# A change to a kernel

A Trainium2 kernel in raw Bass. Each change is traced through the code before it is run; then its result is given, and at the end why.

## The inputs

From the reference program:

~~~python
D_MODEL = 1024
BATCH = 1
SEQ = 256
DEPTH = 2
DEC_BATCH = 8
DEC_SEQ = 4
PAST_LEN = 2048
PAGE_SIZE = 128
N_META = 16
CONV_WIDTH = 31
D_CONV = D_MODEL
N_HEADS = D_MODEL // 64
QK_NOPE = 64
QK_ROPE = 32
V_HEAD = 64
KV_LORA = 4 * QK_NOPE
Q_LORA = D_MODEL // 2
ROPE_BASE = 10000.0
Q_BLOCK = 128
D_FF = 2816
N_EXPERTS = 8
TOP_K = 2
D_EXPERT = 7 * D_MODEL // 2
N_CONV_LAYERS = (DEPTH + 1) // 2
N_ATTN_LAYERS = DEPTH // 2
N_DENSE_LAYERS = (DEPTH + 1) // 2
N_MOE_LAYERS = DEPTH // 2
ALPHA = (2.0 * DEPTH) ** 0.25
BETA = (8.0 * DEPTH) ** -0.25
SM_SCALE = (QK_NOPE + QK_ROPE) ** -0.5
LN_EPS = 1e-5
RMS_EPS = 1e-6
kernel_name = 'conformer_mla_hybrid_decode_step'
~~~

The reference program's inputs, by name, type and shape:

~~~text
x_prompt: float32 [1, 256, 1024]
x_sample: float32 [8, 4, 1024]
state_conv: float32 [1, 8, 30, 1024]
cache_ckv: float32 [1, 160, 128, 256]
cache_krope: float32 [1, 160, 128, 32]
page_table: int32 [8, 16]
meta_tokens: float32 [16, 1024]
conv_w_in: float32 [1, 1024, 2048]
conv_b_in: float32 [1, 2048]
conv_w_dw: float32 [1, 31, 1024]
conv_b_dw: float32 [1, 1024]
conv_ln_g: float32 [1, 1024]
conv_ln_b: float32 [1, 1024]
conv_w_out: float32 [1, 1024, 1024]
mla_w_in: float32 [1, 1024, 800]
mla_g_q: float32 [1, 512]
mla_g_kv: float32 [1, 256]
mla_w_uq: float32 [1, 512, 16, 96]
mla_w_uk: float32 [1, 256, 16, 64]
mla_w_uv: float32 [1, 256, 16, 64]
mla_w_out: float32 [1, 16, 64, 1024]
ffn_w_gu: float32 [1, 1024, 5632]
ffn_w_down: float32 [1, 2816, 1024]
moe_w_router: float32 [1, 1024, 8]
moe_w_gu: float32 [1, 8, 1024, 7168]
moe_w_down: float32 [1, 8, 3584, 1024]
ln_g: float32 [2, 2, 1024]
ln_b: float32 [2, 2, 1024]
~~~

## The kernel

This version passes the check below. Parts that the changes do not touch are left out, as marked.

~~~python
from contextlib import ExitStack
import numpy as np
import concourse.bass as bass
from concourse import mybir
F32 = mybir.dt.float32
F32R = mybir.dt.float32r
I32 = mybir.dt.int32
ALU = mybir.AluOpType
ACT = mybir.ActivationFunctionType
AX = mybir.AxisListType.X
P = 128
D = 1024
DC = D // P
# ... lines 14 to 18 left out
PAGES = PAST // PAGE
# ... lines 20 to 26 left out
NEXP, DEXP = 8, 3584
# ... lines 28 to 34 left out
TAIL = T - TAIL0
# ... lines 36 to 42 left out
SLOTS = P
MAX_JOBS = 12
# ... lines 45 to 48 left out
RAW, SPLIT = 6, 3
UNIT = 2048
AHEAD = 2
U_CIN, U_COUT = 0, 8
U_GU = U_COUT + 4
U_DOWN = U_GU + FC
# ... lines 55 to 62 left out
assert U_MOE % 6 == 4 and MAX_JOBS * SLOTS > 2 * T
# ... lines 64 to 76 left out
assert len(ORDER) == JOB_UNITS
# ... lines 78 to 84 left out
HALF = SLOTS // 2
SMALL_AFTER = (2, 2, 1, 2, 2, 1, 2)
FIRST_JOBS = 4
# ... lines 88 to 90 left out
def first_jobs_schedule():
# ... lines 92 to 95 left out
    assert not left_h and not left_s
    seq = []
    def add(pattern, stages):
# ... lines 99 to 102 left out
        assert not any(left.values())
    for n, (x, d) in enumerate(phases[:-1]):
        before = phases[n - 1] if n else None
# ... lines 106 to 121 left out
assert len(FIRST_UNITS) == FIRST_JOBS * JOB_UNITS
# ... lines 123 to 139 left out
SWITCH = len(FIRST_UNITS) - RAW
# ... lines 141 to 143 left out
ROWS = {"A": HALF, "B": HALF, "C": HALF // 2, "H": HALF // 2}
# ... lines 145 to 147 left out
PLACES = SLOTS + PLAIN
assert PLACES % HALF == 0
LEAST_OUT = PLACES + (NEXP - FIRST_JOBS) * SLOTS
# ... lines 151 to 153 left out
assert SWITCH % RAW == 0 and JOB_UNITS % RAW == 0 and SPLIT_FIRST % F_SPLIT == 0
# ... lines 155 to 157 left out
assert VEC_ROWS <= P
# ... lines 159 to 166 left out
def build(nc, x_prompt, x_sample, state_conv, cache_ckv, cache_krope, page_table, meta_tokens,
# ... lines 168 to 173 left out
    base = -(-nc.sbuf_base // 64) * 64
    limit = nc.sbuf_usable_end
    def place(name, off, shape, dt=F32):
        size = int(np.prod(shape[1:])) * 4
        assert base + off + size <= limit, (name, off, size)
        return nc.alloc_sbuf_tensor_at(name, shape, dt, offset=base + off)
    def sem(name):
        return ctx.enter_context(nc.semaphore(name))
    class Region:
        def __init__(self, start, end):
            self.at, self.end = start, end
        def __call__(self, name, shape, dt=F32):
            t = place(name, self.at, shape, dt)
            self.at += int(np.prod(shape[1:])) * 4
            self.at = -(-self.at // 32) * 32
            assert self.at <= self.end, (name, self.at, self.end)
            return t
    KB = 1024
    ACTV = T * DC * 4
    raw = place("raw", 0, [P, RAW, UNIT])
    w_hi = place("w_hi", 48 * KB, [P, SPLIT, UNIT], F32R)
    w_lo = place("w_lo", 72 * KB, [P, SPLIT, UNIT], F32R)
    raw_more = [place("raw6", 64 * KB, [P, UNIT]), place("raw7", 88 * KB, [P, UNIT])]
    A0 = 96 * KB
    xres = place("xres", A0, [P, DC, T])
    x_hi = place("x_hi", A0 + ACTV, [P, DC, T], F32R)
    x_lo = place("x_lo", A0 + 2 * ACTV, [P, DC, T], F32R)
    work = place("work", A0 + 3 * ACTV, [P, DC, T])
    sq = place("sq", A0 + 4 * ACTV, [P, DC, T])
    Z0 = A0 + 5 * ACTV
    LIM = limit - base
    cst = Region(Z0, LIM)
    ident = cst("ident", [P, P])
    ones = cst("ones", [P, P])
    before = cst("before", [P, P])
# ... lines 209 to 217 left out
    Z = cst.at
    vrow = place("vrow", A0 + 4 * ACTV, [P, P])
    ln_rows = place("ln_rows", A0 + ACTV, [P, DC, T])
    ln_delta, ln_dsq = ln_rows[:, DC - 1], ln_rows[:, DC - 2]
    sq0 = place("sq0", A0 + 2 * ACTV, [P, DC, T])
    cv = Region(Z, LIM)
    gate = cv("gate", [P, 2, T])
    htmp = cv("htmp", [P, 2, T])
    gu_end = cv.at
    u_p = cv("u_p", [P, DC, HIST + T_P])
    u_s = cv("u_s", [P, DC, DEC_B, HIST + DEC_T])
    xtok = cv("xtok", [P, 3, D])
    hist_at = cv.at
    hist = cv("hist", [P, 2, D])
    u_new = cv("u_new", [P, DC, T_S])
    edge = xtok
    u4_at = cv.at
    u4 = [cv("u4_0", [P, SHIFTS, U4]), place("u4_1", hist_at, [P, SHIFTS, U4])]
    tap_w = cv("tap_w", [P, 2, SHIFTS, TAP_STEPS, GROUP])
    w4 = cv("w4", [P, SHIFTS, DC, TAP_STEPS])
    ident4 = cv("ident4", [P, GROUP])
    prod = xtok[:].rearrange("p a n -> p (a n)")[:, 0:T_S * TAPS].rearrange("p (s t k) -> p s t k", s=DEC_B, t=DEC_T)
    tap_rows = place("tap_rows", u4_at, [TAPS, D])
    ff = Region(gu_end, LIM)
    h_hi = ff("h_hi", [P, FC, T], F32R)
    h_lo = ff("h_lo", [P, FC, T], F32R)
    at_ = Region(Z, LIM)
# ... lines 245 to 247 left out
    causal_t_at = at_.at
# ... lines 249 to 255 left out
    qrT_at = at_.at
    qrT = at_("qrT", [P, HEADS // 4, T])
    wukT_at = at_.at
    wukT = at_("wukT", [P, HEADS // 2, LORA])
    cq_at = at_.at
# ... lines 261 to 267 left out
    cq = Region(cq_at, LIM)
# ... lines 269 to 271 left out
    rms_kv = place("rms_kv", A0 + 3 * ACTV + 8 * KB, [P, T])[:]
    wuk = kt[:].rearrange("p a b r -> p (a b r)").rearrange("p (c n) -> p c n", c=RC)
    pa = Region(A0 + 3 * ACTV, Z0)
# ... lines 275 to 278 left out
    sc = place("sc", 48 * KB + third, [P, 2, 2, 3 * P])
    pT = place("pT", 72 * KB + third, [P, 2, 2, 3 * P])
    kvn = [place("kvn0", A0 + ACTV, [P, PAGES, LORA]), place("kvn1", (U_MOUT + 4) % RAW * UNIT * 4, [P, PAGES, LORA]),
           place("kvn2", A0 + 3 * ACTV, [P, PAGES, LORA])]
    assert U_MOUT % RAW == 0
    krn = [place("krn0", A0 + ACTV + PAGES * LORA * 4, [P, PAGES, ROPE]),
           place("krn1", A0 + 3 * ACTV + PAGES * LORA * 4, [P, PAGES, ROPE])]
# ... lines 286 to 294 left out
    kT = place("kT", 48 * KB, [P, 4, RC, 4 * P])
    sp_ = Region(64 * KB, 72 * KB)
    p_s = sp_("p_s", [P, 2, 4 * P])
    p_t = sp_("p_t", [P, 2 * 4, P])
    sm = Region(88 * KB, 96 * KB)
# ... lines 300 to 302 left out
    sm = Region(94 * KB, 96 * KB)
# ... lines 304 to 312 left out
    mo = Region(Z, LIM)
    xt = mo("xt", [P, 3, D])
    acc = mo("acc", [P, 3, D])
    w_rt = mo("w_rt", [P, DC, NEXP])
    lt8 = mo("lt8", [P, NEXP, NEXP])
    cmp_ = mo("cmp_", [P, MAX_JOBS, NEXP])
# ... lines 319 to 338 left out
    jobf = mo("jobf", [P, MAX_JOBS + 2])
    jobi = mo("jobi", [P, MAX_JOBS + 2], I32)
    slot_i = mo("slot_i", [P, 2, 2, 3], I32)
    xt_hi = place("xt_hi", mo.at, [P, 3, D], F32R)
# ... lines 343 to 345 left out
    xt_lo = place("xt_lo", mo.at, [P, 3, D], F32R)
# ... lines 347 to 350 left out
    me = Region(A0 + ACTV, Z0)
# ... lines 352 to 354 left out
    picks = place("picks", me.at, [P, 3, PLACES], F32R)
    hh = me("hh", [P, WIDE])
    xrow = me("xrow", [P, D])
    y_row = me("y_row", [P, D])
    gbc = me("gbc", [P, D])
    bbc = me("bbc", [P, D])
    sqt = place("sqt", A0, [P, D])
    gx = Region(A0 + ACTV + 24 * KB, Z0)
# ... lines 363 to 366 left out
    lgT = sg[0:NEXP, 512:512 + T]
    GATHER_HI, GATHER_LO = (4, 6, 2), (5, 7, 3)
    COMB_BANKS = (0, 2, 6)
    ADD_AFTER = {12: (0,), 19: (1,), 25: (2,), JOB_UNITS - 2: (3, 4, 5)}
    y_s = {x: xt[:, i % 3, 512 * (i // 3):512 * (i // 3) + D // TILES[x]] for i, x in enumerate(FIRST_ROWS)}
    stat = place("stat", A0 + 4 * KB, [P, 3, 4])
    lastw = place("lastw", A0 + 4352, [P, 12, 3])
# ... lines 374 to 380 stand in the diff
    ps = ctx.enter_context(nc.psum_tensor("ps", [P, 8, 512], F32))
    HALF_MEAN = 2.0 / D
    ln_m0 = [rstd[:], gate[:, 0], ln_rows[:, DC - 3], xt[:, 0, 0:T]]
    ln_sq_of = [sq0, sq, sq, sq]
    ln_banks = [(4, 5), (6, 7), (6, 7), (6, 7)]
    def ln_base(n):
        return 0 if n == 0 else DC + 2 + 4 * (n - 1)
# ... lines 388 to 398 left out
    raw_ready = [sem(f"raw_ready{i}") for i in range(RAW)]
    raw_more_ready = [sem(f"raw_ready{i}") for i in range(RAW, F_RAW)]
# ... lines 401 to 410 left out
    ln_ready = sem("ln_ready")
# ... lines 412 to 424 left out
    attc = sem("attc")
# ... lines 426 to 432 left out
    u4_ready = [sem(f"u4_ready{b}") for b in range(2)]
    u4_more = [sem(f"u4_more{b}") for b in range(2)]
    tap_w_ready = sem("tap_w_ready")
    tap_w_used = sem("tap_w_used")
# ... lines 437 to 460 left out
    table_ready = sem("table_ready")
    m_g, m_gh, m_gl, m_sg, m_h, m_hT, m_hTc, m_hTl, m_yc = [
        sem("mo_" + n) for n in ("rows_turned", "g_hi", "g_lo", "silu", "h", "h_t", "hT_hi", "hT_lo", "y_copied")]
    f_gt, f_gh, f_gl, f_sm, f_sp, f_hm, f_hp, f_t, f_th, f_tl, f_ts, f_fl = [
        sem("first_" + n) for n in ("rows_turned", "g_hi", "g_lo", "silu", "silu_s", "h", "h_s",
                                    "h_t", "hT_hi", "hT_lo", "hT_s", "flushed")]
    ranked = sem("ranked")
# ... lines 468 to 473 stand in the diff
    rows_ld = sem("rows_ld")
    y_back = sem("y_back")
    slot_made = sem("slot_made")
    last_pe = sem("last_pe")
    last_act = sem("last_act")
    last_dve = sem("last_dve")
    fin_out = sem("fin_out")
# ... lines 481 to 492 left out
    def slot(u, n):
        return raw[:, u % RAW, 0:n]
# ... lines 495 to 503 left out
    def unit_loads(u):
        if u < U_COUT:
            return pair_unit(u, w_in, P * u, D)
        if u < U_GU:
            return block_unit(u, w_o, 0, 8, 256 * (u - U_COUT))
        if u < U_DOWN:
            return pair_unit(u, f_gu, P * (u - U_GU), FF)
# ... lines 511 to 528 left out
    def raw_target(u):
        return 32 * (u // RAW + 1)
    def moe_slot_base(s):
        return 32 * len([u for u in range(U_MOE) if u % RAW == s])
    def moe_raw_target(k, j):
        u = U_MOE + k
        first = (u % RAW - U_MOE) % RAW
        in_first = 16 * len([q for q in range(SWITCH) if q % F_RAW == u % RAW])
        return moe_slot_base(u % RAW) + in_first + 16 * ((k - first) // RAW + 1) + j * (16 * JOB_UNITS // RAW)
# ... lines 538 to 564 left out
    def tail_values(to, i):
        a, q = divmod(i, 2)
        rows = slice(VH * a, VH * a + VH)
        return to[rows, q:DC:2, TAIL0:T], ps[rows, q + 4 * a, 0:4 * TAIL].rearrange("p (i t) -> p i t", t=TAIL)
# ... lines 569 to 583 left out
    def raw_place(k):
        return k % F_RAW if k < SWITCH else (U_MOE + k) % RAW
    def last_in_place(k):
        return max([q for q in range(k) if raw_place(q) == raw_place(k)], default=None)
    def first_raw(k):
        i = raw_place(k)
        return raw[:, i] if i < RAW else raw_more[i - RAW][:]
    def first_ready(k):
        i = raw_place(k)
        return raw_ready[i] if i < RAW else raw_more_ready[i - RAW]
    def first_raw_wait(engine, k):
# ... lines 595 to 597 left out
        else:
            engine.wait_ge(first_ready(k), (moe_slot_base(i) if i < RAW else 0) + 16 * (k // F_RAW + 1))
# ... lines 600 to 611 left out
    def tap_row(m):
        return w_dw[:, m, 0:TAPS].unsqueeze(1).unsqueeze(1).broadcast_to([P, DEC_B, DEC_T, TAPS])
    HALF_PAGES = PAGES // 2
    def page_numbers(engine, s, i):
        at = s * PAGES + HALF_PAGES * i
        _, numbers = nc.values_load_multi_w_load_instructions(pages[0:1, at:at + HALF_PAGES], [engine.engine], min_val=0,
                                                              max_val=cache_ckv.shape[1] - 1)
# ... lines 619 to 627 left out
    def shift_rows(engine, m, shifts, ready):
        engine.wait_ge(group_free, m + 1)
        if m >= 2:
            engine.wait_ge(tap_w_used, m - 1)
        for s in shifts:
            for g in range(SHIFTS):
                n = min(U4, U4_READ - s)
                engine.dma_start(u4[m % 2][GROUP * s:GROUP * s + GROUP, g, 0:n], u_p[GROUP * g:GROUP * g + GROUP, m, s:s + n]
                                 ).then_inc(ready[m % 2], 16)
    @block.sync
    def _(sp):
        sp.dma_start(xtok[N_META:P, 0], x_prompt[0, 0:P - N_META]).then_inc(x_ld, 16)
        sp.dma_start(xtok[:, 1], x_prompt[0, P - N_META:2 * P - N_META]).then_inc(x_ld, 16)
        def load(u):
            if u >= RAW:
                sp.wait_ge(lo_done, u - RAW + 1)
            for o, i in unit_loads(u):
                sp.dma_start(o, i).then_inc(raw_ready[u % RAW], 16)
        sp.wait_ge(x_ld, 5 * 16)
        load(0)
        load(1)
# ... lines 649 to 660 stand in the diff
                u = U_GU + r
                sp.wait_ge(lo_done, it * 6 + (u - RAW + 1))
                v = slot(u, UNIT).rearrange("p (c a n) -> p c a n", c=8, a=2)
                for a in range(2):
                    sp.dma_start(v[:, :, a, :], gu_v[:, :, a, bass.ds(it * 6 + r, 1), :].rearrange("p c j n -> p c (j n)")
                                 ).then_inc(raw_ready[u % RAW], 16)
        for u in range(U_GU + 18, U_MOE):
            load(u)
# ... lines 669 to 703 left out
        def fetch_unit(to, src, ready):
            sp.dma_start(to.rearrange("p (c n) -> p c n", n=512 if src.shape[-1] == 512 else WIDE), src).then_inc(ready, 16)
# ... lines 706 to 710 left out
        for k, (kind, x, s, part) in enumerate(FIRST_UNITS):
            if k == 0:
                sp.wait_ge(lo_done, U_MOE)
            if k >= RAW:
                wait_place_free(sp, k)
            fetch_unit(first_raw(k), downs[x](s, part, x == "H") if kind == "down" else gates[x](kind, s, part, x == "H"), first_ready(k))
            if k == RAW + 4:
                sp.wait_ge(rows_sent, 6 * 16)
                sp.dma_start(xrow[:], rows_in[PLACES:PLACES + SLOTS]).then_inc(rows_ld, 16)
        sp.wait_ge(table_ready, 1)
        n_jobs = sp.value_load(jobi[0:1, MAX_JOBS:MAX_JOBS + 1], min_val=NEXP - FIRST_JOBS, max_val=MAX_JOBS - FIRST_JOBS)
        def fetch_job(j, at, next_rows, after_first=False):
            e = sp.value_load(jobi[0:1, at], min_val=0, max_val=NEXP - 1)
            gate, down = gate_src(e), down_src(e)
            for k, (kind, s, part) in enumerate(ORDER):
                u = U_MOE + k
                if after_first and k < RAW:
                    wait_place_free(sp, len(FIRST_UNITS) + k)
                else:
                    sp.wait_ge(lo_done, j * JOB_UNITS + (SPLIT_FIRST + u - RAW + 1))
                fetch_unit(slot(u, UNIT), down(s, part) if kind == "down" else gate(kind, s, part), raw_ready[u % RAW])
                if k == RAW + 2:
                    sp.wait_ge(m_g, j + 1)
                    sp.dma_start(xrow[:], rows_in[next_rows]).then_inc(rows_ld, 16)
        fetch_job(0, slice(0, 1), slice(PLACES + SLOTS, PLACES + 2 * SLOTS), after_first=True)
        with sp.Fori(1, n_jobs) as j:
# ... lines 737 to 745 left out
    def _(pool):
# ... lines 747 to 751 left out
        nc.gpsimd.memset(zrow[:], 0.0).then_inc(zrow_made, 1)
        nc.gpsimd.memset(eps[:, 1:2], RMS_EPS).then_inc(consts_made, 1)
        pool.wait_ge(consts_made, 6)
        nc.gpsimd.affine_select(out=ident[:], in_=ident[:], compare_op=ALU.is_equal, fill=0.0, base=0,
                                pattern=[[-1, P]], channel_multiplier=1).then_inc(consts_made, 1)
        nc.gpsimd.affine_select(out=before[:], in_=before[:], compare_op=ALU.is_gt, fill=0.0, base=0,
# ... lines 758 to 763 stand in the diff
        nc.gpsimd.memset(causal_s[:], 0.0).then_inc(attc, 1)
        pool.wait_ge(attc, 3)
        nc.gpsimd.affine_select(out=causal, in_=causal, compare_op=ALU.is_ge, fill=NEG, base=0,
                                pattern=[[-1, P]], channel_multiplier=1).then_inc(attc, 1)
        nc.gpsimd.iota(row_i[:], pattern=[[0, 1]], base=0, channel_multiplier=1).then_inc(attc, 1)
        nc.gpsimd.iota(key_f[:], pattern=[[1, QT]], base=0, channel_multiplier=0,
# ... lines 770 to 795 left out
        nc.gpsimd.iota(jobf[:], pattern=[[1, MAX_JOBS + 2]], base=0, channel_multiplier=0,
# ... lines 797 to 800 left out
            nc.gpsimd.memset(pick[:, i:i + 1], float(r)).then_inc(rt_const, 1)
        pool.wait_ge(ln_scaled, DC * 4)
        nc.gpsimd.iota(place_no, pattern=[[1, PLACES]], base=0, channel_multiplier=0,
                       allow_small_or_imprecise_dtypes=True).then_inc(rt_const, 1)
        pool.wait_ge(rt_const, 6 + FIRST_JOBS)
        nc.gpsimd.affine_select(out=lt8[:], in_=lt8[:], compare_op=ALU.is_gt, fill=0.0, base=0,
                                pattern=[[1, NEXP], [-1, NEXP]], channel_multiplier=0).then_inc(rt_const, 1)
# ... lines 808 to 814 stand in the diff
                pool.indirect_dma_start(out=rows_in, out_offset=bass.IndirectOffsetOnAxis(ap=slot_i[0:n, 0, o, b:b + 1], axis=0),
                                        in_=xt[0:n, b], in_offset=None).then_inc(rows_sent, 16)
        for x in FLUSHED:
            pool.wait_ge(f_fl, FLUSHED[x] + 1)
            r0, n, w = SLOTS + FIRST_ROW[x], ROWS[x], D // TILES[x]
            for a in range(TILES[x]):
                pool.dma_start(rows_out[r0:r0 + n, w * a:w * a + w], y_s[x][n * a:n * a + n]).then_inc(f_st, 16)
# ... lines 822 to 825 left out
        for b, (t0, n) in enumerate(TB):
            for o in range(2):
                pool.indirect_dma_start(out=y_tok[2 * b + o][0:n], out_offset=None, in_=rows_out,
# ... lines 829 to 831 left out
    def _(act):
# ... lines 833 to 848 left out
        def split(u, it=None, late=False):
# ... lines 850 to 852 left out
            act.wait_ge(raw_ready[u % RAW], raw_target(u) + (0 if it is None else it * 32))
            if u >= SPLIT:
                act.wait_ge(unit_used, extra + (u - SPLIT + 1))
            todo = split_copies(u, w_hi[:, u % SPLIT], raw[:, u % RAW])
            for o, i in todo:
                last = nc.scalar.activation(o, i, ACT.Copy)
            last.then_inc(hi_done, 1)
        for c in range(DC):
            act.wait_ge(xpose, c + 1)
            if c % 2 == 0:
                nc.scalar.activation(xres[:, c], ps[:, 4 + c % 4, 0:T], ACT.Copy)
            nc.scalar.activation(x_hi[:, c], ps[:, 4 + c % 4, 0:T], ACT.Copy).then_inc(xin_raw, 1)
# ... lines 865 to 878 stand in the diff
            split(U_CIN + m + AHEAD)
            act.wait_ge(unit_used, U_CIN + m + 1)
            if m >= 2:
# ... lines 882 to 891 stand in the diff
                nc.scalar.activation(ln_sq_of[n][:, c], work[:, c], ACT.Square).then_inc(ln_sq, 1)
        def root(n):
            squares(n, (DC - 2, DC - 1))
            act.wait_ge(ln_ready, ln_base(n + 1))
            nc.scalar.activation(rstd[:], rstd[:], ACT.Sqrt, bias=eps[:, 0:1]).then_inc(ln_std, 1)
        def layer_norm(n, out, func, g, b):
            root(n)
            for c in range(DC):
                act.wait_ge(ln_scaled, DC * n + c + 1)
# ... lines 901 to 907 stand in the diff
            if i == 1:
                act.wait_ge(edge_copied, 1)
                act.dma_start(new_conv_p[0, 0], edge[HALF:HALF + HIST, 0]).then_inc(edge_out, 16)
                for s_ in range(DEC_B):
                    act.dma_start(new_conv_s[0, s_, HIST - DEC_T:HIST], edge[DEC_T * s_:DEC_T * s_ + DEC_T, 1]).then_inc(edge_out, 16)
        squares(1, range(DC - 2))
        layer_norm(1, xres, ACT.Identity, lambda c: lng[:, 0, c:c + 1], lambda c: lnb[:, 0, c:c + 1])
        def gate_silu(r, it=0):
            if isinstance(it, int):
                split(U_GU + 6 * it + r + AHEAD)
            else:
                split(U_GU + r + AHEAD, it)
            act.wait_ge(unit_used, it * 6 + (U_GU + r + 1))
# ... lines 921 to 923 left out
            for r in range(6):
                gate_silu(r, it)
        for r in range(FC - 18):
            gate_silu(r, 3)
        for i in range(12):
            if i == 9:
                squares(2, range(DC - 2))
# ... lines 931 to 936 stand in the diff
        for i in range(3):
            split(U_MIN + i + AHEAD)
        act.wait_ge(group_free, G_MIN + 2)
        nc.scalar.activation(sq[:, 0:4], cq_f[:], ACT.Square).then_inc(mla_act, 1)
        split(U_MIN + 3 + AHEAD)
        act.wait_ge(mla_pe, 1)
        nc.scalar.activation(rstd[:], ps[:, 6, 0:T], ACT.Sqrt, scale=1.0 / QLORA, bias=eps[:, 1:2]).then_inc(rms_rt, 1)
# ... lines 944 to 1046 left out
        for i in range(4):
            at, of = tail_values(x_hi, i)
            nc.scalar.activation(at, of, ACT.Copy).then_inc(ln_hi, 1)
# ... lines 1050 to 1058 left out
        for i in range(6):
            b, hf = divmod(i, 2)
            n = TB[b][1]
            act.wait_ge(rt_pe, ROWS_TURNED[i])
            nc.scalar.activation(xt_hi[0:n, b, 512 * hf:512 * hf + 512], ps[0:n, ROW_BANKS[i], :], ACT.Copy)
            nc.scalar.activation(xt[0:n, b, 512 * hf:512 * hf + 512], ps[0:n, ROW_BANKS[i], :], ACT.Copy).then_inc(rt_act, 1)
        act.wait_ge(rt_dve, 1)
# ... lines 1066 to 1072 stand in the diff
        def rows_upper(n, bank):
            act.wait_ge(m_g, n)
            nc.scalar.activation(g_hi[:], ps[:, bank:bank + 2, :].rearrange("p b (c s) -> p (b c) s", s=SLOTS), ACT.Copy).then_inc(m_gh, 1)
        def split_moe(k, j):
            u = U_MOE + k
            act.wait_ge(raw_ready[u % RAW], moe_raw_target(RAW + k, j))
            act.wait_ge(unit_used, j * JOB_UNITS + (FIRST_JOBS * JOB_UNITS + u - SPLIT + 1))
            nc.scalar.activation(w_hi[:, u % SPLIT], raw[:, u % RAW], ACT.Copy).then_inc(hi_done, 1)
# ... lines 1081 to 1096 left out
        for k in range(len(FIRST_UNITS) + 1):
            e = k - 1
            if k == TABLE_AT:
                act.wait_ge(table_ready, 1)
                n_jobs = act.value_load(jobi[0:1, MAX_JOBS:MAX_JOBS + 1], min_val=NEXP - FIRST_JOBS, max_val=MAX_JOBS - FIRST_JOBS)
                last_job = act.value_load(jobi[0:1, MAX_JOBS + 1:MAX_JOBS + 2], min_val=NEXP - FIRST_JOBS - 1, max_val=MAX_JOBS - FIRST_JOBS - 1)
# ... lines 1103 to 1116 left out
            if e in LAST_DOWNS:
# ... lines 1118 to 1122 left out
                nc.scalar.activation(y_s[x], ps[:, 6 if x == "H" else 7, 0:D // TILES[x]], ACT.Copy).then_inc(f_fl, 1)
# ... lines 1124 to 1137 left out
        def job(j, last=False):
            for k in range(JOB_UNITS):
# ... lines 1140 to 1150 left out
                if k - 1 in TURN_AFTER:
                    s = TURN_AFTER[k - 1]
                    act.wait_ge(m_hT, j * STEPS + (s + 1))
                    to, of = turned(s)
                    nc.scalar.activation(hT_hi[:, to], of, ACT.Copy).then_inc(m_hTc, 1)
                if k - 1 == NEXT_AFTER and not last:
                    rows_upper(j + 2, 6)
                if k - 1 == NEXT_AFTER and last:
                    act.wait_ge(last_pe, 1)
                    nc.scalar.activation(comb[:], ps[:, 6, 0:3 * P], ACT.Copy).then_inc(last_act, 1)
        with act.Fori(0, last_job) as j:
            job(j)
        act.dma_start(gbc[:], ln_g[1, 1:2].broadcast_to([P, D])).then_inc(fin_ld, 16)
# ... lines 1164 to 1170 stand in the diff
            nc.scalar.activation(sqt[0:n], acc[0:n, b], ACT.Copy, accum_out=stat[0:n, b, 0:1]).then_inc(fin_a, 1)
            act.wait_ge(fin_a, 4 * b + 1)
            nc.scalar.activation(stat[0:n, b, 1:2], stat[0:n, b, 0:1], ACT.Copy, scale=-1.0 / D).then_inc(fin_a, 1)
            act.wait_ge(fin_a, 4 * b + 2)
            nc.scalar.activation(sqt[0:n], acc[0:n, b], ACT.Square, bias=stat[0:n, b, 1:2], accum_out=stat[0:n, b, 2:3]).then_inc(fin_a, 1)
            act.wait_ge(fin_a, 4 * b + 3)
            nc.scalar.activation(stat[0:n, b, 3:4], stat[0:n, b, 2:3], ACT.Sqrt, scale=1.0 / D, bias=eps[0:n, 0:1]).then_inc(fin_a, 1)
        act.wait_ge(stores, STORES * 16)
    @block.vector
    def _(v):
# ... lines 1181 to 1190 left out
        def split(u, it=None, late=False):
# ... lines 1192 to 1194 left out
            his = [o for o, _ in split_copies(u, w_hi[:, u % SPLIT], raw[:, u % RAW])]
            los = split_copies(u, w_lo[:, u % SPLIT], raw[:, u % RAW])
# ... lines 1197 to 1227 left out
        def add_taps(m):
            wp = work[:, m, 0:T_P]
            chain(V.tensor_tensor(prod, windows(m), tap_row(m), ALU.mult))
            chain(V.reduce_sum(work[:, m, T_P:T], prod.rearrange("p s t k -> p (s t) k"), AX))
            V.tensor_scalar(work[:, m, T_P:T], work[:, m, T_P:T], b_dw[:, m:m + 1], None, ALU.add)
            v.wait_ge(tap_w_used, m + 1)
            V.tensor_scalar(wp, ps[:, 6 + m % 2, 0:T_P], b_dw[:, m:m + 1], None, ALU.add).then_inc(ln_ready, 1)
# ... lines 1235 to 1240 left out
        for m in range(8):
# ... lines 1242 to 1244 left out
            V.scalar_tensor_tensor(out=u_p[:, m, HIST:], in0=a[:, 0:T_P], scalar=b_in[:, m:m + 1],
                                   in1=gate[:, m % 2, 0:T_P], op0=ALU.add, op1=ALU.mult)
            last = V.scalar_tensor_tensor(out=u_s[:, m, :, HIST:], in0=a[:, T_P:T].rearrange("p (s t) -> p s t", s=DEC_B),
                                          scalar=b_in[:, m:m + 1],
                                          in1=gate[:, m % 2, T_P:T].rearrange("p (s t) -> p s t", s=DEC_B),
                                          op0=ALU.add, op1=ALU.mult)
# ... lines 1251 to 1265 stand in the diff
        distance(0, (DC - 2, DC - 1))
        V.tensor_copy(u_new[:].rearrange("p c (s t) -> p c s t", s=DEC_B), u_s[:, :, :, HIST:]).then_inc(ln_ready, 1)
        def layer_norm(n, out, split_x=True):
            mean_at, var_at = ln_banks[n]
            at = {}
            def center(c):
                mark(V.tensor_tensor(work[:, c], work[:, c], ln_delta, ALU.subtract))
                at[c] = n_own[0]
            v.wait_ge(ln_mean, 2 * n + 2)
            chain(V.tensor_scalar(ln_delta, ps[:, mean_at, 0:T], 1.0 / D, None, ALU.mult))
# ... lines 1276 to 1280 left out
            V.scalar_tensor_tensor(out=rstd[:], in0=ps[:, var_at, 0:T], scalar=1.0 / D, in1=ln_dsq,
                                   op0=ALU.mult, op1=ALU.subtract).then_inc(ln_ready, 1)
# ... lines 1283 to 1285 left out
            for c in range(DC + 1):
                if c < DC:
                    v.wait_ge(dve, at[c])
# ... lines 1289 to 1294 left out
        def norm_sums(n, i):
            if i == 0:
                mark(V.tensor_tensor(rstd[:], work[:, 0], work[:, 1], ALU.add))
            elif i == 1:
                settle()
                chain(V.tensor_tensor(rstd[:], rstd[:], work[:, 2], ALU.add))
                V.tensor_tensor(rstd[:], rstd[:], work[:, 3], ALU.add).then_inc(ln_ready, 1)
            elif i == 2:
# ... lines 1303 to 1305 left out
                V.tensor_tensor(rstd[:], work[:, 4], work[:, 5], ALU.add).then_inc(ln_ready, 1)
# ... lines 1307 to 1310 left out
                V.tensor_tensor(sq[:, 0], sq[:, 0], sq[:, 2], ALU.add).then_inc(ln_ready, 1)
# ... lines 1312 to 1319 left out
        for i in range(4):
            split(U_COUT + i + AHEAD)
            if i == 0:
                v.wait_ge(edge_ready, 1)
                V.tensor_copy(edge[HALF:HALF + HIST, 0].rearrange("p (b n) -> p b n", b=2), ps[HALF:HALF + HIST, 6:8, :])
# ... lines 1325 to 1331 left out
        def ffn_h(r, it=0):
            if isinstance(it, int):
                split(U_GU + 6 * it + r + AHEAD)
            else:
                split(U_GU + r + AHEAD, it)
# ... lines 1337 to 1385 left out
        V.tensor_tensor(ckvT[:], ckvT[:], rms_kv.unsqueeze(1).broadcast_to([P, RC, T]), ALU.mult).then_inc(mla_dve, 1)
# ... lines 1387 to 1400 left out
        def maxima_of(j):
# ... lines 1402 to 1404 left out
            if j < PAIRS:
                blocks = ps[:, b0:b0 + 2, 0:3 * P].rearrange("p a (b k) -> p a b k", k=P)
                masked = blocks[:, :, 0:3:2]
                chain(V.tensor_tensor(masked, masked, causal.unsqueeze(1).unsqueeze(1).broadcast_to([P, 2, 2, P]), ALU.add))
                chain(V.reduce_max(top, blocks, AX))
                chain(V.tensor_tensor(top[:, :, 1], top[:, :, 1], top[:, :, 2], ALU.max))
            else:
                masked = ps[:, b0:b0 + 2, 2 * P:T_P]
                chain(V.tensor_tensor(masked, masked, causal_t[:].unsqueeze(1).broadcast_to([P, 2, QT]), ALU.add))
                chain(V.reduce_max(top[:, :, 0], ps[:, b0:b0 + 2, 0:T_P], AX))
            V.tensor_scalar(neg, top, -SM_SCALE, None, ALU.mult).then_inc(p_sm, 1)
        def norm(j):
# ... lines 1417 to 1419 left out
            if j < PAIRS:
# ... lines 1421 to 1423 left out
                V.tensor_tensor(blocks, blocks, inv.unsqueeze(3).broadcast_to([P, 2, 3, P]), ALU.mult).then_inc(p_nm, 1)
            else:
                chain(V.reciprocal(inv[:, :, 0], total[:, :, 0]))
                row = sc[:, b, :, 0:T_P]
                V.tensor_tensor(row, row, inv[:, :, 0:1].broadcast_to([P, 2, T_P]), ALU.mult).then_inc(p_nm, 1)
# ... lines 1429 to 1565 left out
        for i in range(4):
            v.wait_ge(ln_hi, DC * 3 + 4 + i + 1)
            at, of = tail_values(x_lo, i)
            V.tensor_tensor(at, of, tail_values(x_hi, i)[0].bitcast(F32), ALU.subtract).then_inc(x_split, 1)
# ... lines 1570 to 1592 left out
        one = lg[:].unsqueeze(3).broadcast_to(every)
        other = lg[:].unsqueeze(2).broadcast_to(every)
        mark(V.tensor_tensor(gt8[:], other, one, ALU.is_gt))
        chain(V.tensor_tensor(eq8[:], other, one, ALU.is_equal))
        chain(V.tensor_tensor(eq8[:], eq8[:], lt8[:].unsqueeze(1).broadcast_to(every), ALU.mult))
# ... lines 1598 to 1615 left out
        chain(V.tensor_tensor(cmp2[:], key.unsqueeze(1).broadcast_to(square), key.unsqueeze(2).broadcast_to(square), ALU.is_gt))
        chain(V.reduce_sum(rank_e, cmp2[:], AX))
        mark(V.tensor_tensor(picked[:], rank_e.unsqueeze(1).broadcast_to(by_first), pick[:].unsqueeze(2).broadcast_to(by_first), ALU.is_equal))
        mark(V.tensor_scalar(heavy, rank_e, 0.0, None, ALU.is_equal))
        chain(V.tensor_scalar(light, rank_e, float(NEXP - len(SMALL)), None, ALU.is_ge))
        mark(V.tensor_tensor(picked[:], picked[:], eidx[:].unsqueeze(1).broadcast_to(by_first), ALU.mult))
        chain(V.scalar_tensor_tensor(out=fewer, in0=light, scalar=-float(HALF / ROWS["H"]), in1=heavy, op0=ALU.mult, op1=ALU.add))
# ... lines 1623 to 1631 left out
        mark(V.scalar_tensor_tensor(out=first_row, in0=heavy, scalar=FIRST_ROW["H"] / HALF, in1=first_row, op0=ALU.mult, op1=ALU.add))
        chain(V.scalar_tensor_tensor(out=key, in0=plain, scalar=float(4 * T), in1=limit_, op0=ALU.mult, op1=ALU.add))
        chain(V.tensor_tensor(jobs[:], jobs[:], plain, ALU.add))
        chain(V.tensor_tensor(cmp2[:], jobs[:].unsqueeze(1).broadcast_to(square), lt8[:], ALU.mult))
# ... lines 1636 to 1640 left out
        mark(V.tensor_tensor(keyt[:], position, key.unsqueeze(1).broadcast_to(tokens), ALU.is_ge))
        chain(V.scalar_tensor_tensor(out=first_row, in0=first_row, scalar=float(HALF), in1=dyn, op0=ALU.mult, op1=ALU.add))
        chain(V.tensor_tensor(shift, shift, first_row, ALU.subtract))
        chain(V.tensor_tensor(keyt[:], keyt[:], shift.unsqueeze(1).broadcast_to(tokens), ALU.mult))
        chain(V.tensor_tensor(keyt[:], keyt[:], first_row.unsqueeze(1).broadcast_to(tokens), ALU.add))
        chain(V.tensor_tensor(keyt[:], keyt[:], position, ALU.add))
        chain(V.tensor_tensor(place_ab[:], one_ab[:], keyt[:].unsqueeze(1).broadcast_to([P, 2, 3, NEXP]), ALU.mult))
# ... lines 1648 to 1655 left out
        def job_table():
            chain(V.tensor_tensor(cmp_[:], jobf[:, 0:MAX_JOBS].unsqueeze(2).broadcast_to([P, MAX_JOBS, NEXP]),
                                  starts[:].unsqueeze(1).broadcast_to([P, MAX_JOBS, NEXP]), ALU.is_ge))
            chain(V.reduce_sum(jobf[:, 0:MAX_JOBS], cmp_[:], AX))
            chain(V.tensor_scalar(jobf[:, 0:MAX_JOBS], jobf[:, 0:MAX_JOBS], -1.0, None, ALU.add))
            chain(V.reduce_sum(jobf[:, MAX_JOBS:MAX_JOBS + 1], jobs[:], AX))
            chain(V.tensor_scalar(jobf[:, MAX_JOBS + 1:MAX_JOBS + 2], jobf[:, MAX_JOBS:MAX_JOBS + 1], -1.0, None, ALU.add))
# ... lines 1663 to 1678 left out
        def split_moe(k, j):
            u = U_MOE + k
            v.wait_ge(hi_done, j * JOB_UNITS + (SPLIT_FIRST + u + 1))
            V.tensor_tensor(w_lo[:, u % SPLIT], raw[:, u % RAW], w_hi[:, u % SPLIT].bitcast(F32), ALU.subtract).then_inc(lo_done, 1)
# ... lines 1683 to 1692 left out
        for k in range(len(FIRST_UNITS) + 1):
# ... lines 1694 to 1698 left out
            if k == TABLE_AT:
                v.wait_ge(table_ready, 1)
                n_jobs = v.value_load(jobi[0:1, MAX_JOBS:MAX_JOBS + 1], min_val=NEXP - FIRST_JOBS, max_val=MAX_JOBS - FIRST_JOBS)
                last_job = v.value_load(jobi[0:1, MAX_JOBS + 1:MAX_JOBS + 2], min_val=NEXP - FIRST_JOBS - 1, max_val=MAX_JOBS - FIRST_JOBS - 1)
# ... lines 1703 to 1724 left out
        def last_places():
            chain(V.tensor_scalar(minus_row[:, 0:1], jobf[:, MAX_JOBS:MAX_JOBS + 1], -float(SLOTS), -float(PLACES), ALU.mult, ALU.add))
# ... lines 1727 to 1742 left out
            chain(V.scalar_tensor_tensor(out=a, in0=y_tok[i][0:n], scalar=first_w[0:n, o, b:b + 1], in1=a, op0=ALU.mult, op1=ALU.add))
        def job(j, last=False):
            for k in range(JOB_UNITS):
                if not last or k + AHEAD < JOB_UNITS:
                    split_moe(k + AHEAD, j)
                if last and k == 2:
                    last_places()
# ... lines 1750 to 1756 stand in the diff
                        add_row(i)
                if k - 1 in HID_AFTER:
                    s = HID_AFTER[k - 1]
                    n = HALVES[s]
                    v.wait_ge(m_sg, j * STEPS + (s + 1))
                    v.wait_ge(unit_used, j * JOB_UNITS + (FIRST_JOBS * JOB_UNITS + U_MOE + k))
                    V.tensor_tensor(hh[:, 0:512 * n], sg[:, 0:512 * n], ps[:, 2:2 + n, :].rearrange("p b n -> p (b n)"), ALU.mult
                                    ).then_inc(m_h, 1)
                if k - 1 in TURN_AFTER:
                    s = TURN_AFTER[k - 1]
                    v.wait_ge(m_hTc, j * STEPS + (s + 1))
                    to, of = turned(s)
                    V.tensor_tensor(hT_lo[:, to], of, hT_hi[:, to].bitcast(F32), ALU.subtract).then_inc(m_hTl, 1)
                if k - 1 == NEXT_AFTER and not last:
                    rows_lower(j + 2, 6)
        with v.Fori(0, last_job) as j:
# ... lines 1773 to 1779 stand in the diff
            n = TB[b][1]
            bank = COMB_BANKS[b]
            v.wait_ge(last_pe, 2 + b + 1)
            V.tensor_tensor(acc[0:n, b], acc[0:n, b], ps[0:n, bank:bank + 2, :].rearrange("p b n -> p (b n)"), ALU.add).then_inc(fin_v, 1)
        def center_last(b):
            n = TB[b][1]
# ... lines 1786 to 1804 left out
    def _(pe):
# ... lines 1806 to 1829 left out
        def warm(n):
            for _ in range(n):
                nc.tensor.matmul(ps[:, 0, :], ones[:], ones[:].unsqueeze(1).broadcast_to([P, 4, P]), start=True, stop=True, skip_group_check=True)
# ... lines 1833 to 1857 left out
        def idle(n, bank):
            for _ in range(n):
                nc.tensor.matmul(ps[:, bank, :], idle_w[:], idle_w[:].unsqueeze(1).broadcast_to([P, 4, P]), start=True, stop=True,
                                 skip_group_check=True)
        def turn_history():
            pe.wait_ge(hist_ld, 32)
            hb = 4 * HIST
            for c in range(DC):
                for b in range(2):
                    at = 2 * hb * (c % 2) + hb * b
                    m = nc.tensor.transpose(ps[:, 4 + c // 2, at:at + hb], hist[0:hb, b, P * c:P * c + P], ident[0:hb, 0:hb])
                if c % 2:
                    m.then_inc(hist_turned, 1)
        def taps(m):
            pe.wait_ge(group_free, m + 1)
            if m < 2:
                pe.wait_ge(hist_copied, m + 3)
            else:
                pe.wait_ge(ln_ready, m - 1)
            pe.wait_ge(tap_w_ready, m + 1)
            last_part = SHIFTS if m == DC - 1 else 0
            pe.wait_ge(u4_ready[m % 2], 16 * (2 * SHIFTS * (m // 2 + 1) + last_part))
            pe.wait_ge(u4_more[m % 2], 16 * (2 * SHIFTS * (m // 2 + 1) - last_part))
            for k in range(TAP_STEPS):
                for g in range(SHIFTS):
                    last = nc.tensor.matmul(ps[GROUP * g:GROUP * g + GROUP, 6 + m % 2, 0:T_P], tap_w[:, m % 2, g, k],
                                            u4[m % 2][:, g, SHIFTS * k:SHIFTS * k + T_P], start=k == 0, stop=k == TAP_STEPS - 1,
                                            skip_group_check=True)
            last.then_inc(tap_w_used, 1)
        for m_ in range(8):
            if m_ == 1:
                pe.wait_ge(vec_ready, 1)
                pe.wait_ge(taps_ready, 1)
            if m_ == 2:
                pe.wait_ge(hist_copied, 2)
# ... lines 1893 to 1904 stand in the diff
                m = nc.tensor.matmul(ps[:, bank, 0:T], ones[:], src(c), start=c == 0, stop=c == chunks - 1)
            if signal is not None:
                m.then_inc(signal, 1)
        def shift_and_spread(n, before):
            mean_at, var_at = ln_banks[n]
            for bank, src, first in before:
                sum_up(bank, src, first, False)
# ... lines 1912 to 1919 left out
        def product_and_norm(n, g0, product):
            mean_at, var_at = ln_banks[n]
            for i in range(4):
                product(i)
                if i == 2:
                    if n == 1:
                        pe.wait_ge(edge_copied, 1)
                    pe.wait_ge(ln_ready, ln_base(n) + 1)
                    sum_up(mean_at, rstd[:], True, True).then_inc(ln_mean, 1)
            pe.wait_ge(ln_ready, ln_base(n) + 3)
# ... lines 1930 to 1937 left out
        pe.wait_ge(ln_ready, DC + 1)
        for c in range(DC):
            cs = slice(P * (c % 4), P * (c % 4) + P)
            nc.tensor.matmul(ps[HALF:HALF + HIST, 6 + c // 4, cs], u_p[:, c, T_P:T_P + HIST], ident[:], start=True, stop=True,
# ... lines 1942 to 1949 left out
        with pe.Fori(0, 3) as it:
            for r in range(6):
                linear(U_GU + r, G_GU + r, 8, pairs, *X, it=it, chunks=DC if r == 0 else None)
        for j in range(18, FC):
            linear(U_GU + j, G_GU + j, 8, pairs, *X)
# ... lines 1955 to 2023 left out
        def tail_latents():
            for h in range(HEADS):
                a, r0 = h % 2, NOPE * (h % 2)
                for c in range(RC):
                    at = TAIL * (4 * c + h % 8 // 2)
                    m = nc.tensor.matmul(ps[:, 2 + 2 * (h // 8) + a, at:at + TAIL], wukT[r0:r0 + NOPE, h // 2, P * c:P * c + P],
# ... lines 2030 to 2170 left out
        def turn_outputs(s):
# ... lines 2172 to 2175 left out
            nc.tensor.matmul(ps[:, O_BANK, 2 * NQ:3 * NQ], o_sb[:, LORA:LORA + 1].broadcast_to([P, P]), fold[:], start=True, stop=True,
# ... lines 2177 to 2258 left out
        for a in range(3):
            m = nc.tensor.matmul(ps[:, 4, NEXP * (a + 1):4 * NEXP], ones[:], selt[:, a].unsqueeze(1).broadcast_to([P, 3 - a, NEXP]),
# ... lines 2261 to 2319 left out
        def large_unit(k, kind, s, part):
            w = first_raw(k)
            first_raw_wait(pe, k)
            for q in range(2 if kind == "down" else 4):
                if kind == "down":
                    c = 2 * part + q
                    plain_tiles("H", 6, D // TILES["H"], hT_x[:, ROWS["H"] * c:ROWS["H"] * c + ROWS["H"]], w, WIDE * q,
# ... lines 2327 to 2333 left out
            for i in range(4):
                at = slice(512 * i, 512 * i + 512)
                wh, wl = w_hi[:, SPLIT_NO[k] % F_SPLIT, at], w_lo[:, SPLIT_NO[k] % F_SPLIT, at]
# ... lines 2337 to 2343 left out
        def small_unit(k, kind, x, s, part):
            w, n = first_raw(k), wide(x, s)
            if kind == "down":
                for q in range(2):
                    c = 2 * part + q
                    a, at = divmod(c, narrow(x, s) // P)
                    m = plain_tiles(x, 7, D // TILES[x], hT_s[:, at, ROWS[x] * a:ROWS[x] * a + ROWS[x]], w, WIDE * q,
# ... lines 2351 to 2357 left out
        for kind, x, s, part in FIRST_SEQ:
# ... lines 2359 to 2375 left out
            if k == TABLE_AT:
                pe.wait_ge(table_ready, 1)
                n_jobs = pe.value_load(jobi[0:1, MAX_JOBS:MAX_JOBS + 1], min_val=NEXP - FIRST_JOBS, max_val=MAX_JOBS - FIRST_JOBS)
                last_job = pe.value_load(jobi[0:1, MAX_JOBS + 1:MAX_JOBS + 2], min_val=NEXP - FIRST_JOBS - 1, max_val=MAX_JOBS - FIRST_JOBS - 1)
# ... lines 2380 to 2440 left out
        pe.wait_ge(last_act, 2)
        for b, (t0, n) in enumerate(TB):
            for h in range(2):
                if h == 1 and b == 0:
                    pe.wait_ge(last_dve, 1 + 3 + 1)
                m = nc.tensor.matmul(ps[0:n, COMB_BANKS[b] + h, :], comb[:, t0:t0 + n], y_row[:, 512 * h:512 * h + 512],
                                     start=True, stop=True, skip_group_check=True)
# ... lines 2448 to 2454 stand in the diff
        'ffn_w_gu', 'ffn_w_down', 'moe_w_router', 'moe_w_gu', 'moe_w_down', 'ln_g', 'ln_b']
_OUTS = [(1, SEQ, D), (DEC_B, DEC_T, D), (1, 1, HIST, D), (1, DEC_B, HIST, D), (1, 1, T_P, LORA), (1, 1, T_P, ROPE),
         (1, DEC_B, DEC_T, LORA), (1, DEC_B, DEC_T, ROPE)]
def kernel(**inputs):
    import concourse.bacc as bacc
    from concourse.bass_utils import run_bass_kernel_spmd
    nc = bacc.Bacc("TRN2", target_bir_lowering=False, num_devices=1)
    arrays, args = {}, []
    cos_t, sin_t = rope_tables()
    for name, a in [(n, np.ascontiguousarray(inputs[n])) for n in _INS] + [("cos_t", cos_t), ("sin_t", sin_t)]:
        arrays["in_" + name] = a
        args.append(nc.dram_tensor("in_" + name, a.shape, mybir.dt.from_np(a.dtype), kind="ExternalInput").ap())
    for i, shape in enumerate(_OUTS):
        args.append(nc.dram_tensor(f"out_{i}", shape, F32, kind="ExternalOutput").ap())
# ... lines 2469 to 2471 left out
~~~

## The check

Each version is built for the chip and then run in the instruction-level simulator with its race detector on. The run must end, and the outputs must be finite and agree with the reference within bounds. A version can fail by a data race, a semaphore race, a deadlock, NaN or inf, wrong values, a read of memory that it has not written, or a refusal by the build. The simulator fills memory that was never written with NaN and refuses most reads of bytes that still belong to an earlier tile.

## Change 1, to the kernel above

~~~diff
--- before.py
+++ after.py
@@ -374,7 +374,9 @@
     slot_no = place("slot_no", A0 + 4608, [P, SLOTS])
     last_t = place("last_t", A0 + 5632, [P, 3, SLOTS])
     comb = place("comb", A0 + 7168, [P, 3 * P])
-    zrow = place("zrow", A0 + 4 * ACTV + 1024, [P, D])
+    zrow_at = (LIM - KB) // 32 * 32
+    assert zrow_at >= max(cv.at, ff.at)
+    zrow = place("zrow", zrow_at, [P, D // 4])
     y_tok = [xt[:, 0], xt[:, 1], xt[:, 2], half_p[:], sg_p[:], hh_p[:]]
     rows_in = nc.dram_tensor("rows_in", [(MAX_JOBS + 1) * SLOTS, D], F32, kind="Internal").ap()
     rows_out = nc.dram_tensor("rows_out", [(MAX_JOBS + 1) * SLOTS, D], F32, kind="Internal").ap()
@@ -468,6 +470,7 @@
     f_st = sem("first_stored")
     zrow_made = sem("zrow_made")
     y_st = sem("y_st")
+    zeroed = sem("zeroed")
     slots_ready = sem("slots_ready")
     rows_lo = sem("rows_lo")
     rows_sent = sem("rows_sent")
@@ -649,12 +652,9 @@
         half = HIST * 4
         for b in range(2):
             sp.dma_start(hist[0:half, b], state_conv[0, 4 * b:4 * b + 4].rearrange("s t d -> (s t) d")).then_inc(hist_ld, 16)
-        for u in range(2, RAW):
+        for u in range(2, U_GU):
             load(u)
-        for m in range(DC):
-            shift_rows(sp, m, (0, 1), u4_ready)
-            if RAW + m < U_GU:
-                load(RAW + m)
+        shift_rows(sp, DC - 1, (0,), u4_ready)
         gu_v = f_gu.rearrange("(c p) (a j n) -> p c a j n", p=P, a=2, n=P)
         with sp.Fori(0, 3) as it:
             for r in range(6):
@@ -758,6 +758,15 @@
                                 pattern=[[1, P]], channel_multiplier=-1).then_inc(consts_made, 1)
         for m in range(DC):
             shift_rows(pool, m, (2, 3) if m < DC - 1 else (2,), u4_more)
+        to = [rows_in[SLOTS * b:SLOTS * b + SLOTS] for b in range(MAX_JOBS + 1)]
+        to += [rows_out[SLOTS * b:SLOTS * b + SLOTS] for b in range(NEXP + 1, MAX_JOBS + 1)]
+        to += [rows_out[LEAST_OUT:LEAST_OUT + HALF], rows_out[LEAST_OUT + HALF:NEXP * SLOTS], rows_out[NEXP * SLOTS:(NEXP + 1) * SLOTS]]
+        pool.wait_ge(zrow_made, 1)
+        for o in to:
+            n = o.shape[0]
+            pool.dma_start(o.rearrange("p (a n) -> p a n", a=4), zrow[0:n].unsqueeze(1).broadcast_to([n, 4, D // 4])).then_inc(zeroed, 16)
+        pool.wait_ge(zeroed, ZERO_STORES * 16)
+        pool.wait_ge(y_st, 16)
         pool.wait_ge(unit_used, U_MIN)
         nc.gpsimd.memset(causal, 0.0).then_inc(attc, 1)
         nc.gpsimd.memset(causal_t[:], 0.0).then_inc(attc, 1)
@@ -808,7 +817,7 @@
         nc.gpsimd.memset(valid[:, 0:2], 1.0).then_inc(rt_const, 1)
         nc.gpsimd.memset(valid[0:TAIL, 2], 1.0).then_inc(rt_const, 1)
         pool.wait_ge(rt_act, 6)
-        pool.wait_ge(y_st, ZERO_STORES * 16)
+        pool.wait_ge(y_st, 16)
         pool.wait_ge(slots_ready, 1)
         for b, (t0, n) in enumerate(TB):
             for o in range(2):
@@ -865,14 +874,6 @@
         for u in range(AHEAD):
             split(u)
         act.dma_start(new_conv_s[0, :, 0:HIST - DEC_T], state_conv[0, :, DEC_T:HIST]).then_inc(stores, 16)
-        def clear_rows(i):
-            if i == 0:
-                act.wait_ge(zrow_made, 1)
-            to = [rows_in[SLOTS * b:SLOTS * b + SLOTS] for b in range(MAX_JOBS + 1)]
-            to += [rows_out[SLOTS * b:SLOTS * b + SLOTS] for b in range(NEXP + 1, MAX_JOBS + 1)]
-            to += [rows_out[0:SLOTS], rows_out[LEAST_OUT:LEAST_OUT + HALF], rows_out[LEAST_OUT + HALF:NEXP * SLOTS], rows_out[NEXP * SLOTS:(NEXP + 1) * SLOTS]]
-            for o in to[i::5]:
-                act.dma_start(o, zrow[0:o.shape[0]]).then_inc(y_st, 16)
         act.wait_ge(consts_made, 8)
         act.wait_ge(vec_ready, 1)
         for m in range(8):
@@ -882,10 +883,7 @@
                 act.wait_ge(group_free, m - 1)
             nc.scalar.activation(gate[:, m % 2], ps[:, group_bank(G_CIN + m) + 1, 0:T], ACT.Sigmoid,
                                  bias=b_in[:, DC + m:DC + m + 1]).then_inc(gate_ready, 1)
-            if m == DC - 1:
-                shift_rows(act, m, (3,), u4_ready)
-            if m >= 3:
-                clear_rows(m - 3)
+            shift_rows(act, m, (0, 1) if m < DC - 1 else (1, 3), u4_ready)
         def squares(n, chunks):
             for c in chunks:
                 act.wait_ge(ln_cent, DC * n + c + 1)
@@ -901,7 +899,8 @@
                 nc.scalar.activation(out[:, c], work[:, c], func, scale=g(c), bias=b(c))
                 nc.scalar.activation(x_hi[:, c], work[:, c], func, scale=g(c), bias=b(c)).then_inc(ln_hi, 1)
         squares(0, range(DC - 2))
-        act.wait_ge(y_st, ZERO_STORES * 16)
+        act.wait_ge(zrow_made, 1)
+        act.dma_start(rows_out[0:SLOTS].rearrange("p (a n) -> p a n", a=4), zrow[:].unsqueeze(1).broadcast_to([P, 4, D // 4])).then_inc(y_st, 16)
         layer_norm(0, sq, ACT.Silu, lambda c: cg[:, c:c + 1], lambda c: cb[:, c:c + 1])
         for i in range(4):
             split(U_COUT + i + AHEAD)
@@ -931,6 +930,8 @@
             split(U_DOWN + i + AHEAD)
         layer_norm(2, xres, ACT.Identity, lambda c: lng[:, 1, c:c + 1], lambda c: lnb[:, 1, c:c + 1])
         act.wait_ge(unit_used, U_MIN)
+        act.wait_ge(zeroed, ZERO_STORES * 16)
+        act.wait_ge(y_st, 16)
         act.dma_start(wuk[:], mla_w_uk[0].rearrange("(c p) h d -> p c (h d)", p=P)).then_inc(wuk_ld, 16)
         act.dma_start(cosT[:], cos_t).then_inc(att_ld, 16)
         act.dma_start(sinT[:], sin_t).then_inc(att_ld, 16)
@@ -1066,7 +1067,7 @@
         nc.scalar.activation(tk[:, 3], tk[:, 2], ACT.Exp).then_inc(rt_act, 1)
         def y_out(j):
             act.wait_ge(unit_used, j * JOB_UNITS + (FIRST_JOBS * JOB_UNITS + U_MOE))
-            act.wait_ge(y_st, j * 16 + ZERO_STORES * 16)
+            act.wait_ge(y_st, j * 16 + 16)
             nc.scalar.activation(y_row[:], ps[:, 4:6, :].rearrange("p b n -> p (b n)"), ACT.Copy).then_inc(m_yc, 1)
             act.wait_ge(m_yc, j + 1)
             act.dma_start(rows_out[bass.ds(j * SLOTS + PLACES, SLOTS)], y_row[:]).then_inc(y_st, 16)
@@ -1164,7 +1165,7 @@
         act.dma_start(bbc[:], ln_b[1, 1:2].broadcast_to([P, D])).then_inc(fin_ld, 16)
         job(last_job, True)
         act.wait_ge(last_pe, 2)
-        act.wait_ge(y_st, n_jobs * 16 + ZERO_STORES * 16)
+        act.wait_ge(y_st, n_jobs * 16 + 16)
         nc.scalar.activation(y_row[:, 0:512], ps[:, 4, :], ACT.Copy).then_inc(last_act, 1)
         for b, (t0, n) in enumerate(TB):
             act.wait_ge(fin_v, b + 1)
@@ -1251,15 +1252,15 @@
             last.then_inc(group_free, 1)
             v.wait_ge(group_free, m + 1)
             if m >= 2:
-                v.wait_ge(tap_w_used, m - 1)
+                add_taps(m - 2)
             every = [P, SHIFTS, TAP_STEPS, GROUP]
             V.tensor_tensor(tap_w[:, m % 2], ident4[:].unsqueeze(1).unsqueeze(1).broadcast_to(every),
                             w4[:, :, m].unsqueeze(3).broadcast_to(every), ALU.mult).then_inc(tap_w_ready, 1)
-            if m >= 1:
-                add_taps(m - 1)
         settle()
         first_mean(0)
+        v.wait_ge(ln_ready, DC - 2)
         distance(0, range(DC - 2))
+        add_taps(6)
         add_taps(7)
         settle()
         v.wait_ge(ln_ready, DC)
@@ -1750,7 +1751,7 @@
                 if last and k == 4:
                     last_one_hot()
                 if last and k == 6:
-                    v.wait_ge(y_st, n_jobs * 16 + ZERO_STORES * 16)
+                    v.wait_ge(y_st, n_jobs * 16 + 16)
                     V.tensor_copy(slot_i[:, 1], rows_f).then_inc(last_dve, 1)
                 if last and k in ADD_AFTER:
                     for i in ADD_AFTER[k]:
@@ -1773,7 +1774,7 @@
             job(j)
         job(last_job, True)
         v.wait_ge(unit_used, n_jobs * JOB_UNITS + (FIRST_JOBS * JOB_UNITS + U_MOE))
-        v.wait_ge(y_st, n_jobs * 16 + ZERO_STORES * 16)
+        v.wait_ge(y_st, n_jobs * 16 + 16)
         V.tensor_copy(y_row[:, 512:D], ps[:, 5, :]).then_inc(last_dve, 1)
         v.wait_ge(fin_ld, 32)
         def add_last(b):
@@ -1893,12 +1894,13 @@
             linear(U_CIN + m_, G_CIN + m_, 8, pairs, *X, arrive=m_ == 0)
             if m_ == 0:
                 turn_history()
-            if m_ >= 1:
-                taps(m_ - 1)
+            if m_ >= 2:
+                taps(m_ - 2)
             if 3 <= m_ <= 6:
                 pe.wait_ge(ln_ready, m_ - 2)
                 m = sum_up(ln_banks[0][0], work[:, m_ - 3], m_ == 3, m_ == 6)
         m.then_inc(ln_mean, 1)
+        taps(6)
         taps(7)
         def stats(n, chunks, bank, src, signal):
             for c in range(chunks):
@@ -2448,7 +2450,7 @@
             m.then_inc(last_pe, 1)
     ctx.close()
 STORES = 1 + 8 + 4
-ZERO_STORES = MAX_JOBS + 1 + MAX_JOBS - NEXP + 4
+ZERO_STORES = MAX_JOBS + 1 + MAX_JOBS - NEXP + 3
 _INS = ['x_prompt', 'x_sample', 'state_conv', 'cache_ckv', 'cache_krope', 'page_table', 'meta_tokens',
         'conv_w_in', 'conv_b_in', 'conv_w_dw', 'conv_b_dw', 'conv_ln_g', 'conv_ln_b', 'conv_w_out',
         'mla_w_in', 'mla_g_q', 'mla_g_kv', 'mla_w_uq', 'mla_w_uk', 'mla_w_uv', 'mla_w_out',
~~~

### Trace

1. Hunks in order.
 - zrow shrinks from [P, D] in `sq` to [P, D // 4] at `zrow_at`, the last KiB below LIM, under an assert against cv.at and ff.at.
 - Semaphore `zeroed` is new.
 - sp loads units 2..U_GU-1 in a row, then runs `shift_rows(sp, DC - 1, (0,), u4_ready)`.
 - pool issues the zero stores and waits on zeroed and y_st. Its scatter waits for y_st 16.
 - act loses clear_rows, issues shift_rows for every m, stores rows_out[0:SLOTS], and waits on zeroed before the wuk load.
 - The y_st waits drop to a base of 16.
 - Vector calls add_taps(m-2) in the loop, then distance, then add_taps(6) and (7). PE runs taps(m_-2), then taps(6) and taps(7). ZERO_STORES loses one.

2. Store count. rows_in gives MAX_JOBS + 1 = 13 stores. rows_out blocks 9..12 give 4, and the last list gives 3, so there are 20. ZERO_STORES = 12 + 1 + 12 - 8 + 3 = 20. Pool and act wait for 320, the full total, so no partial DMA completion can satisfy either wait. rows_out[0:SLOTS] is counted on y_st alone, as 16.

3. Shapes. `o.rearrange("p (a n) -> p a n", a=4)` is [n, 4, 256], and the source is zrow[0:n] with a step-0 middle dimension, also [n, 4, 256]. Partitions come from dim 0 and only the source repeats. The Trainium skill's DMA page allows a repeated source and warns only about a repeated destination. The 1 KiB runs are legal.

4. Does the new place fit? T = 304. cv after Z is gate and htmp 4864, u_p 9664, u_s 8704, xtok 12288, hist 8192 and u_new 1024. With U4 near 300, u4_0 is about 4800; then tap_w 8192, w4 1024 and ident4 128. That is about 58880 bytes. ff is 4864 + 53504 = 58368. Z0 is 98304 + 48640 = 146944, plus 1536 for the three printed constants. The remaining cst lines are left out, so the total cannot be formed. The assert makes any overlap with cv or ff a build refusal, and that risk stays open.

5. u4 counts, four DMAs per shift. Buffer 0 gets 8 from act for each of m = 0, 2, 4, 6: 8, 16, 24, 32. PE waits for 16 times those. Buffer 1 gets 8, 16, 24 for m = 1, 3, 5. At m = 7, act's (1, 3) adds 8 and sp's (0,) adds 4, giving 36, and PE waits for 16 * (32 + 4). u4_more[1] reaches 24 + 4 = 28, and PE waits for 16 * (32 - 4). Every shift of m = 7 is issued once: 0 by sp, 1 and 3 by act, 2 by pool.

6. Can m = 7 increments satisfy the m = 5 wait? `engine.wait_ge(tap_w_used, m - 1)` is 6 at m = 7, so taps(5) has finished. The same wait protects u4[1] from being overwritten. At m = 3, tap_w_used 2 means taps(1) is done. At m = 0 and 1 the only gate is group_free m + 1, which pool's shifts of the same tiles also use. For m = 1, group_free 2 needs linear(1), queued on PE behind turn_history, so hist beneath u4[1] has been read.

7. Deadlock through act? At m = 2 act has split unit 4 and written the gate, then waits for group_free 3 and tap_w_used 1. Vector signals group_free 3 before add_taps(0). PE runs linear(2), whose split came two trips earlier, then taps(0). That needs tap_w_ready 1, hist_copied 3 and the u4 loads of trip 0, and act has issued its share.
 At m = 5 act needs tap_w_used 4, from taps(3) on PE trip 5. That needs ln_ready 2, add_taps(1) on vector trip 3. After taps(3), sum_up waits for ln_ready 3, add_taps(2), on vector trip 4.
 At m = 7 taps(5) needs ln_ready 4, add_taps(3) of trip 5. Each edge points to an earlier trip or to an instruction earlier in the same one, so no cycle forms.

8. Vector tile reuse. tap_w[:, m % 2] is rewritten after `add_taps(m - 2)`, which contains `v.wait_ge(tap_w_used, m - 1)`, the same value as the removed wait. At m = 7 that is 6. PE taps(6) writes bank 6 behind ln_ready 5, when add_taps(4) has read it. taps(7) writes bank 7 behind ln_ready 6, after add_taps(5). Vector reads one of the banks while PE writes the other, so no collision arises.

9. The tail. After the loop add_taps(0..5) have run and ln_ready is 6. PE signals ln_mean from the m_ = 6 sum, which needs ln_ready 4 only. first_mean can therefore proceed, and `v.wait_ge(ln_ready, DC - 2)` completes the writes of work[:, 0..5] before distance reads them. A same-engine read-after-write on Vector needs such a wait or an explicit drain; the VectorE page warns that the automatic DRAIN does not make it safe.
 Does add_taps(6) wait on anything held by vector? taps(6) needs tap_w_ready 7 and ln_ready 5, both already given. taps(7) needs 8 and 6, also given. The two calls share prod, but the product and its reduction are chained in each. The second distance follows ln_ready 8, and u_new raises it to 9, as PE's DC + 1 wait expects.

10. act squares for chunks 0..5 write sq0, which aliases x_lo. Act waited for unit_used 8 in trip 7, so linear(7) has read it. layer_norm(0) writes `sq`, where zrow no longer lies, so removing that y_st wait is harmless.

11. sp loads. Unit 6 waits for lo_done 1, and unit 11 for lo_done 6, from splits that depend on no later sp command. Raw slots are free by then. shift_rows on sp then waits for group_free 8 and tap_w_used 6, neither of which needs U_GU loads.

12. zrow's lifetime. Pool and act read it only after zrow_made. Later the attention and MoE regions may cover it. Pool waits for zeroed 320 and y_st 16 before its memsets. Act waits for both before wuk.
 Vector has no such wait: can it write there first? Its MLA trips should split a unit AHEAD, and U_MIN + 2 needs a hi_done that act gives only after its zeroed wait. Those vector lines, and sp's lines 669 to 703, are left out, so this closes only as far as the printed order shows.

13. DRAM order. Pool's scatter into rows_in follows its own zeroed wait. act's y_out stores follow act's zeroed wait. y_out(0) waits for y_st 16, job j for 16j + 16, and the final waits are n_jobs * 16 + 16, which matches one initial store. Pool's wait for y_st needs act past squares, which needs only conv work that pool has already fed. Act's zeroed wait comes much later. No circle appears.

14. Weighing. No certain fault was found. The remaining risks are the fit assert of step 4 and an unordered write over zrow in a left-out line. The riskiest new access is the read of zrow by the zero stores against attention tiles, closed by `act.wait_ge(zeroed, ZERO_STORES * 16)` and pool's pair of waits. The forecast is a pass.

Verdict before the run: it passes the check (chance of passing: 80 in 100).

### Result

The version passed the check. It also gave the right result on a Trainium2 chip.

## Why change 1 passed

A near version failed with a data race:

~~~text
RaceCondition: Single-core race (core 0)
READ(zrow_202) without proper synchronization with prior op WRITE(key_f_103) which is Pool instruction #100, but this READ is only synchronized with Pool instructions through #14. The current op is SDMA packets on HWDGE queue of Activation (qActDynamicHW) engines 0,1,2,3,4,5,6,7,8,9,10,11,12,13,14,15 (#87 on engine 0).
Prior Instruction I-3493 :  PL Iota out=[dt.float32@key_f_103_set:[[16, 128], [1, 16]]] pattern=[[1, 16]] base=0 channel_multiplier=0  update:S[attc]++1
[cut]
~~~

From that version to this one:

~~~diff
--- before.py
+++ after.py
@@ -767,4 +767,5 @@
             pool.dma_start(o.rearrange("p (a n) -> p a n", a=4), zrow[0:n].unsqueeze(1).broadcast_to([n, 4, D // 4])).then_inc(zeroed, 16)
         pool.wait_ge(zeroed, ZERO_STORES * 16)
+        pool.wait_ge(y_st, 16)
         pool.wait_ge(unit_used, U_MIN)
         nc.gpsimd.memset(causal, 0.0).then_inc(attc, 1)
@@ -899,4 +900,6 @@
                 nc.scalar.activation(x_hi[:, c], work[:, c], func, scale=g(c), bias=b(c)).then_inc(ln_hi, 1)
         squares(0, range(DC - 2))
+        act.wait_ge(zrow_made, 1)
+        act.dma_start(rows_out[0:SLOTS].rearrange("p (a n) -> p a n", a=4), zrow[:].unsqueeze(1).broadcast_to([P, 4, D // 4])).then_inc(y_st, 16)
         layer_norm(0, sq, ACT.Silu, lambda c: cg[:, c:c + 1], lambda c: cb[:, c:c + 1])
         for i in range(4):
@@ -929,5 +932,4 @@
         act.wait_ge(unit_used, U_MIN)
         act.wait_ge(zeroed, ZERO_STORES * 16)
-        act.dma_start(rows_out[0:SLOTS].rearrange("p (a n) -> p a n", a=4), zrow[:].unsqueeze(1).broadcast_to([P, 4, D // 4])).then_inc(y_st, 16)
         act.wait_ge(y_st, 16)
         act.dma_start(wuk[:], mla_w_uk[0].rearrange("(c p) h d -> p c (h d)", p=P)).then_inc(wuk_ld, 16)
~~~

The likeliest place to break was zrow's lifetime. It now sits at `zrow_at`, where later attention tiles land, and two queues read it: twenty stores from Pool, counted on `zeroed`, and one to `rows_out[0:SLOTS]` from Activation, counted on `y_st`. Before its attention memsets and iotas Pool waits for `zeroed` at 20 × 16 = 320 and then runs `pool.wait_ge(y_st, 16)`, so both sets of reads have ended.

The near version lacked that second wait and issued Activation's store only after `act.wait_ge(unit_used, U_MIN)`, a point Pool also passes. Nothing ordered that store against Pool's `key_f` iota. The message names exactly this pair: a READ of zrow_202 on Activation's HWDGE queue and the prior WRITE of key_f_103 by the Pool Iota.

The rule comes from the DMA skill page: the ordering a kernel author has for a DMA is its full completion semaphore, so an engine that reuses its source bytes waits for it, directly or through an engine that has waited. `zeroed` cannot stand in, because the Activation store does not raise it. Moving the store before `layer_norm(0, ...)` starts it early; the Pool wait supplies the order. Either edit alone: not run.

The trace in hindsight. Step 12 decided it: zrow is covered later, and Pool waits for `zeroed` 320 and `y_st` 16 before its memsets; step 14 names that pair as the closing lines. Step 4 could not form the space total, since the remaining constants are left out; the build's success settles the assert. Step 12 rested on left-out Vector and sp lines; the simulator pass reports no race there in the run made. The chip result was right too.

To carry over. When a DMA source buffer is moved under tiles of a later phase, list every queue that reads it, and check that each engine that first overwrites those bytes waits, directly or through an engine that has waited, for the full completion count of every such read, on each semaphore used.
